# Hybrid layer: SSD and attention branches, gated mixing, and routed experts

A Trainium2 kernel in Tile, and a series of changes to it. Each change is traced through the code, then its result is given.

The kernel projects 256 tokens through column blocks of `w_in`, with each weight split into a high and a low part so that three TensorE products stand for one fp32 product. `tick` advances a clock after each block. `later` files small pieces of work for a coming clock, and the generators `prep`, `ssd`, `attention` and `gated` run in between as side tasks that wait through `need`. Weight splits, activations and expert tiles share the ten 16 KiB slots of `gran`, while smaller tags such as `w1` and `w4` have four slots each and PSUM has eight banks. The two branches are merged, mixed and normalised, and tokens are then routed to experts through one-hot matmuls; semaphores generated from reads and writes in code order keep the engines in step.

## The inputs

The reference program's inputs, by name, type and shape:

~~~text
x: float32 [1, 256, 1024]
w_in: float32 [1, 1024, 8736]
conv_w: float32 [1, 4, 3072]
conv_b: float32 [1, 3072]
dt_bias: float32 [1, 32]
a_log: float32 [1, 32]
d_skip: float32 [1, 32]
ssm_norm_w: float32 [1, 2048]
w_ssm_out: float32 [1, 2048, 1024]
attn_sinks: float32 [1, 16]
w_attn_out: float32 [1, 1024, 1024]
b_gates: float32 [1, 2048]
w_mix_out: float32 [1, 1024, 1024]
ln1_g: float32 [1, 1024]
ln1_b: float32 [1, 1024]
w_router: float32 [1, 1024, 32]
b_router: float32 [1, 32]
w_gate_up: float32 [1, 32, 1024, 2048]
b_gate_up: float32 [1, 32, 2048]
w_down: float32 [1, 32, 1024, 1024]
b_down: float32 [1, 32, 1024]
ln2_g: float32 [1, 1024]
ln2_b: float32 [1, 1024]
~~~

## The kernel

This version passes the check below. Parts that the changes do not touch are left out, as marked.

~~~python
import math
from contextlib import ExitStack
import concourse.bass as bass
import concourse.tile as tile
from concourse import mybir
from concourse._compat import with_exitstack
F = mybir.dt.float32
R = mybir.dt.float32r
I32 = mybir.dt.int32
AF = mybir.ActivationFunctionType
OP = mybir.AluOpType
AX = mybir.AxisListType
P = 128
D = 1024
NT = 256
KD = D // P
DI = 2048
NH = 32
NG = 4
NE = 32
CAP = 64
ALPHA = 2.0 ** 0.25
OFF_Z, OFF_XBC, OFF_DT, OFF_Q, OFF_K, OFF_V, OFF_G = 0, 2048, 5120, 5152, 6176, 6432, 6688
NEG = -1.0e30
NPAIR = 10
AH = 9
EXP_LN = "natural_log_exp_and_others"
EXP_TANH = "exp_and_others"
SILU = "silu_and_others"
OVER, AL = 27, 7
BIAS = 12 * 18 + 4
DT, DD, DE = 2, 6, 2
D3 = 4
L1 = 2
LG, LS = 1, 1
R1, R2 = 2.0, 2.0
SIDE = {"bank": 4, "xe": 1, "w4": 4}
TB = {"w1": 4, "w2": 3, "w4": 4}
@with_exitstack
def hybrid_layer(ctx, tc, x, w_in, conv_w, conv_b, dt_bias, a_log, d_skip, norm_w, w_ssm_out,
                 sinks, w_attn_out, b_gates, w_mix, ln1_g, ln1_b, w_router, b_router,
                 w_gate_up, b_gate_up, w_down, b_down, ln2_g, ln2_b, out, cap=CAP):
    nc = tc.nc
    ctx.enter_context(tc.manual_schedule())
    const = ctx.enter_context(tc.tile_pool(name="const", bufs=1))
    gran = ctx.enter_context(tc.tile_pool(name="gran", bufs=NPAIR))
    dram = ctx.enter_context(tc.tile_pool(name="dram", bufs=1, space=bass.MemoryType.DRAM))
    lone = ctx.enter_context(tc.tile_pool(name="lone", bufs=1))
    psum = ctx.enter_context(tc.tile_pool(name="psum", bufs=8, space=bass.MemoryType.PSUM))
    def ptile(name, dt=F):
        return gran.tile([P, 4096], dt, name=name, tag="g")
    def pair(name, dt=F):
        t = ptile(name, dt)
        return t[:, 0:2048], t[:, 2048:4096]
    def bank(name):
        return psum.tile([P, 512], F, name=name, tag="bank")
    def act(o, i, func=AF.Copy, **kw):
        return nc.scalar.activation(o, i, func, **kw)
    def tt(o, a, b, op):
        return nc.vector.tensor_tensor(o, a, b, op=op)
    def ts(o, a, s1, s2, op0, op1=None):
        if op1 is None:
            return nc.vector.tensor_scalar(o, a, s1, None, op0=op0)
        return nc.vector.tensor_scalar(o, a, s1, s2, op0=op0, op1=op1)
    def stt(o, a, s, b, op0, op1, **kw):
        return nc.vector.scalar_tensor_tensor(o, a, s, b, op0=op0, op1=op1, **kw)
    def mm(o, l, r, start, stop):
        return nc.tensor.matmul(o, l, r, start=start, stop=stop)
    def rows(ap, n, off=0):
        return bass.AP(tensor=ap.tensor, offset=ap.offset + off, ap=[[0, P], [1, n]])
    def sub_lo(lo, src, hi):
        tt(lo, src, hi.bitcast(F), OP.subtract)
    stream = []
    def add(ap, b):
        stream.append((ap, b))
    def w_cols(w, k0, nk, c0, nb):
        return w[0, k0 * P:(k0 + nk) * P, c0:c0 + nb].rearrange("(k p) n -> p k n", p=P)
    st = {"dma": 0, "split": 0, "la": 1}
    raws, splits = {}, {}
    single = lone.tile([P, 2048], F, name="single")
    ring = pair("ring")
    early, used, turn_ = {}, [-1, -1], [0]
    def load_raw(i, t):
        ap, nb = stream[i]
        t3 = t.rearrange("p (k n) -> p k n", n=nb)
        nk = 2048 // nb // len(halves(i))
        for k in range(len(halves(i))):
            nc.sync.dma_start(t3[:, k * nk:k * nk + nk], ap[:, k * nk:k * nk + nk])
        raws[i] = t
    def prefetch_raw():
        while st["dma"] < S_E:
            i = st["dma"]
            if i not in early:
                if used[turn_[0]] >= st["split"]:
                    break
                load_raw(i, ring[turn_[0]])
                used[turn_[0]] = i
                turn_[0] ^= 1
            st["dma"] += 1
    def load_early(*idx):
        for i, t in zip(idx, pair("ring")):
            early[i] = t
            load_raw(i, t)
    moe = [0]
    def prefetch(upto):
        while moe[0] < min(upto, len(stream) - S_E):
            m = moe[0]
            ap, nb = stream[S_E + m]
            t = ptile(f"w{m}").rearrange("p (k n) -> p k n", n=nb)
            last = S_E + m == len(stream) - 1
            for ks in (slice(0, 2), slice(2, 3), slice(3, 4)) if last else (slice(0, 4096 // nb),):
                nc.sync.dma_start(t[:, ks], ap[:, ks])
            raws[S_E + m] = t
            moe[0] += 1
    def halves(i):
        return [slice(0, 1024), slice(1024, 2048)] if i == 0 else [slice(0, 2048)]
    clock, due = [0], {}
    def later(d, fn):
        due.setdefault(clock[0] + d, []).append(fn)
    def run_due():
        for t in sorted(t for t in due if t <= clock[0]):
            for fn in due.pop(t):
                fn()
    def weights(i):
        prefetch_raw()
        split_ahead(i)
        prefetch_raw()
        nb = stream[i][1]
        return tuple(t.rearrange("p (k n) -> p k n", n=nb) for t in splits.pop(i))
    def expert_weights(n):
        m = n // 2
        prefetch(m + 1 + st["ahead"])
        t = raws[S_E + m]
        nk = t.shape[1] // 2
        return t[:, nk * (n % 2):nk * (n % 2) + nk].rearrange("p k (h n) -> p (k h) n", n=1024)
# ... lines 136 to 149 left out
    def add_in(off, n):
        for j in range(n):
            add(w_cols(w_in, 0, 8, off + 256 * j, 256), 256)
    ORDER = ([("k", 0), ("v", 0)] + [("c", j) for j in (8, 9, 10, 11)]
# ... lines 154 to 162 left out
    S_AO = len(stream)
    for j in range(4):
        add(w_cols(w_attn_out, 0, 8, 256 * j, 256), 256)
    S_SO = len(stream)
# ... lines 167 to 169 left out
    S_MIX = len(stream)
# ... lines 171 to 173 left out
    S_E = len(stream)
# ... lines 175 to 183 left out
    work = front.enter_context(tc.tile_pool(name="work", bufs=2))
    def w1(shape, name, dt=F):
        return work.tile(shape, dt, name=name, tag="w1", bufs=TB["w1"])
    def w2(shape, name):
        return work.tile(shape, F, name=name, tag="w2", bufs=TB["w2"])
    def w4(shape, name):
        return work.tile(shape, F, name=name, tag="w4", bufs=TB["w4"])
    def sm(name, n=64, dt=F):
        return work.tile([P, n], dt, name=name, bufs=1)
    def s64(name, shape=(P, 64), dt=F):
        return work.tile(list(shape), dt, name=name, tag="s64", bufs=6)
# ... lines 195 to 204 left out
    dtb = work.tile([32, 1], F, name="dtb", bufs=1)
# ... lines 206 to 218 left out
    ident = const.tile([P, P], F, name="ident")
# ... lines 220 to 224 left out
    slt = const.tile([P, P], F, name="slt")
# ... lines 226 to 229 left out
    io64 = const.tile([P, 2, 64], F, name="io64")
# ... lines 231 to 247 left out
    left = dict(SIDE)
    def need(d, when=None, **n):
        return clock[0] + d, when, n
    def done(**n):
        for k, v in n.items():
            left[k] += v
    def start(d, *gens):
        later(d, lambda: tasks.extend((t, next(t)) for t in gens))
# ... lines 256 to 268 left out
    def tick(end):
        clock[0] += 1
        if end:
            pend[0] = True
        else:
            run_due()
            side()
    def side():
        owed[0] = min(owed[0] + st.get("rate", 0), 4)
        while owed[0] >= 1 and advance():
            owed[0] -= 1
    def mm3(o, hi, lo, s, ah, al, first=True, last=True):
        for k in range(8):
            mm(o, hi[:, k, s], ah[:, k], first and k == 0, False)
            mm(o, hi[:, k, s], al[:, k], False, False)
        for k in range(8):
            mm(o, lo[:, k, s], ah[:, k], False, last and k == 7)
    nxt = [0]
    def take():
        nxt[0] += 1
        w = weights(nxt[0] - 1)
        if pend[0]:
            pend[0] = False
            side()
        return w
    def wstat(evac, delay=1):
        hi, lo = take()
        for b in range(2):
            o = bank("ws")[:, 0:NT]
            mm3(o, hi, lo, slice(b * P, (b + 1) * P), xh, xl)
            if delay:
                later(delay, lambda b=b, o=o: evac(b, o))
            else:
                evac(b, o)
            tick(b == 1)
# ... lines 304 to 309 left out
    def dt_parts():
        act(wdth, wdt)
        sub_lo(wdtl, wdt, wdth)
    def dt_product():
        pdt = bank("pdt")
        for k in range(8):
            mm(pdt[0:32, 0:NT], wdth[:, k], xh[:, k], k == 0, False)
            mm(pdt[0:32, 0:NT], wdth[:, k], xl[:, k], False, False)
            mm(pdt[0:32, 0:NT], wdtl[:, k], xh[:, k], False, k == 7)
        pc = bank("pc")
        nc.tensor.transpose(pc[:, 0:120], cnat[0:120], ident[0:120, 0:120])
        nc.tensor.transpose(pc[:, 128:144], gnat, ident[0:16, 0:16])
        act(ccol[:, 0:120], pc[:, 0:120], scale=0.5)
        act(gcol, pc[:, 128:144], scale=0.5)
        ts(dtT, pdt[0:32, 0:NT], dtb[:, 0:1], None, OP.add)
    def dt_chain():
        pdn = bank("pdn")
        for c in range(2):
# ... lines 328 to 331 left out
        act(u, dtr, AF.Abs)
        act(u, u, AF.Exp, scale=-1.0)
        act(nega, alog, AF.Exp)
        den = s64("sp_d")
        ts(den, u, 2.0, None, OP.add)
        nc.vector.reciprocal(den, den)
        s_ = s64("sp_s")
        tt(s_, u, den, OP.mult)
        s2 = s64("sp_s2")
        tt(s2, s_, s_, OP.mult)
        q_ = s64("sp_q")
        ts(q_, s2, 1.0 / 17.0, None, OP.mult)
        for n in (15, 13, 11, 9, 7, 5, 3):
            stt(q_, q_, 1.0 / n, s2, OP.add, OP.mult)
        stt(q_, q_, 1.0, s_, OP.add, OP.mult)
        ts(dtv, dtr, 0.0, None, OP.max)
        stt(dtv, q_, 2.0, dtv, OP.mult, OP.add)
        stt(av.rearrange("p (c h) -> p c h", c=2), dtv3, -1.0,
            nega[:, None, :].to_broadcast([P, 2, 32]), OP.mult, OP.mult)
    sz = pair("sz")
    BC = sz[1].rearrange("p (s g t) -> p s g t", s=2, g=4)
    qT, cb_t = pair("qcb")
    qT = qT.rearrange("p (b t) -> p b t", t=NT)
    xs = pair("xs")
    xd = pair("xd")
    def conv_block(blk, ps, dst):
        a = w1([P, NT], "cacc")
        w = [ccol[:, 24 * t + blk:24 * t + blk + 1] for t in range(4)]
        act(a, ps, AF.Identity, scale=w[3], bias=ccol[:, 96 + blk:97 + blk])
        def taps():
            for t in (2, 1, 0):
                n = NT - (3 - t)
                stt(a[:, 3 - t:], ps[:, 0:n], w[t], a[:, 3 - t:], OP.mult, OP.add)
        later(1, taps)
        later(2, lambda: act(dst, a, AF.Tanh))
        later(3, lambda: stt(dst, dst, 1.0, a, OP.add, OP.mult))
    def x_natural(j, xc):
        for c in range(2):
            pb = bank(f"xb{j}_{c}")
            for b in range(2):
                nc.tensor.transpose(pb[:, b * P:(b + 1) * P], xc[:, b, c * P:(c + 1) * P], ident)
            pv4 = pb[:, 0:256].rearrange("p (h d) -> p h d", d=64)
            hs = slice(4 * j, 4 * j + 4)
            cs = slice(256 * j, 256 * j + 256)
            tt(xs[c][:, cs].rearrange("p (h d) -> p h d", d=64), pv4,
               dtv3[:, c, hs].unsqueeze(2).to_broadcast([P, 4, 64]), OP.mult)
            tt(xd[c][:, cs].rearrange("p (h d) -> p h d", d=64), pv4,
               dsk[:, hs].unsqueeze(2).to_broadcast([P, 4, 64]), OP.mult)
    def conv(j):
        xc = w2([P, 2, NT], "xc") if j < 8 else None
        def ev(b, ps):
            if j >= 8:
                s, g = divmod(2 * j + b - 16, 4)
                conv_block(2 * j + b, ps, BC[:, s, g])
            else:
                conv_block(2 * j + b, ps, xc[:, b])
                if b:
                    later(5, lambda: x_natural(j, xc))
        wstat(ev, 0)
    cb_t = cb_t.rearrange("p (s g t) -> p s g t", s=4, g=4)
    Bn, cbm, c1 = cb_t[:, 0], [cb_t[:, 1], cb_t[:, 2]], cb_t[:, 3]
    eac, dte = sm("eac", 32), sm("dte", 32)
    ready = set()
    def prep():
        for c in range(2):
            yield need(1, bank=1)
            cs = slice(c * P, (c + 1) * P)
            pb = bank(f"cb{c}").rearrange("p (g t) -> p g t", g=4)
            for g in range(4):
                mm(pb[:, g], BC[:, 0, g, cs], BC[:, 1, g, cs], True, True)
            tt(cbm[c], pb, tle[:, None, :].to_broadcast([P, 4, P]), OP.mult)
            done(bank=1)
        yield need(1, bank=1)
        pb = bank("bnat").rearrange("p (g t) -> p g t", g=4)
        for g in range(4):
            nc.tensor.transpose(pb[:, g], BC[:, 0, g, 0:P], ident)
        act(Bn, pb)
        act(c1, BC[:, 1, :, P:2 * P])
        done(bank=1)
    acn = sm("acn")
    accd = dram.tile([64, P], F, name="accd")
    def decays():
        pa = bank("pacum")
        for c in range(2):
            mm(pa[:, 32 * c:32 * c + 32], tle, av[:, 32 * c:32 * c + 32], True, True)
        mm(pa[:, 64:96], tgt, av[:, 0:32], True, True)
        act(acn, pa[:, 0:64])
        act(eac, pa[:, 32:64], AF.Exp)
        act(dte, pa[:, 64:96], AF.Exp)
    def decay_rows():
        pr = bank("acT")
        nc.tensor.transpose(pr[0:64, 0:P], acn, ident)
        acT = w1([64, P], "acT")
        act(acT, pr[0:64, 0:P])
        nc.scalar.dma_start(accd, acT)
    def ssd(c, g):
        gcs = slice(512 * g, 512 * g + 512)
        yield need(0, w4=1, xe=1 - c)
        E = w4([P, 8, P], "E")
        r = 32 * c + 8 * g
        nc.gpsimd.dma_start(E, accd[r:r + 8].unsqueeze(0).to_broadcast([P, 8, P]))
        if c == 0:
            xe = w2([P, 512], "xe")
            nc.gpsimd.tensor_tensor(xe.rearrange("p (h d) -> p h d", d=64),
                                    xs[0][:, gcs].rearrange("p (h d) -> p h d", d=64),
                                    dte[:, 8 * g:8 * g + 8].unsqueeze(2).to_broadcast([P, 8, 64]), op=OP.mult)
        yield need(DE)
        for h in range(8):
            act(E[:, h], E[:, h], AF.Relu, scale=-1.0, bias=acn[:, r + h:r + h + 1])
        act(E, E, AF.Exp, scale=-1.0)
        later(1, lambda: tt(E, E, cbm[c][:, g, None, :].to_broadcast([P, 8, P]), OP.mult))
        yield need(1, (lambda: g in ready) if c else None, bank=1)
        if c == 0:
            pst = bank(f"st{g}")
            mm(pst, Bn[:, g], xe, True, True)
        else:
            po = bank(f"yo{g}")
            mm(po, c1[:, g], xs[0][:, gcs], True, True)
            def ev():
                tt(po.rearrange("p (h d) -> p h d", d=64), po.rearrange("p (h d) -> p h d", d=64),
                   eac[:, 8 * g:8 * g + 8].unsqueeze(2).to_broadcast([P, 8, 64]), OP.mult)
                tt(xd[1][:, gcs], po, xd[1][:, gcs], OP.add)
                done(bank=1)
            later(1, ev)
        yield need(2, bank=1)
        py = bank(f"yd{c}{g}")
        for h in range(8):
            mm(py[:, 64 * h:64 * h + 64], E[:, h], xs[c][:, 512 * g + 64 * h:512 * g + 64 * h + 64], True, True)
        def add_y():
            tt(xd[c][:, gcs], py, xd[c][:, gcs], OP.add)
            done(bank=1, w4=1)
            ready.add((c, g))
            if c == 0:
                act(xs[0][:, gcs], pst)
                later(1, lambda: ready.add(g))
                done(bank=1, xe=1)
        later(1, add_y)
    kv_t = single
    kT = kv_t[:, 0:1024].rearrange("p (s b t) -> p s b t", s=2, b=2)
    vn = kv_t[:, 1024:1536].rearrange("p (c n) -> p c n", c=2)
    att = {}
    def attention(kv, b):
        ns = 1 + b
        nk = ns * P
        srcs = [1, 0] if b else [0]
        yield need(0, bank=2, w4=1)
        sc = w4([P, 4, 256], "sc")
        pbs = [bank(f"s{kv}{b}{par}").rearrange("p (h n) -> p h n", h=2) for par in range(2)]
        for pr in range(2):
            for i, src in enumerate(srcs):
                for par in range(2):
                    rs = slice(64 * par, 64 * par + 64)
                    mm(pbs[par][:, pr, i * P:(i + 1) * P], qT[rs, 2 * kv + pr, b * P:(b + 1) * P],
                       kT[rs, (kv + par) % 2, kv // 2, src * P:(src + 1) * P], True, True)
        mx, es, sums = [work.tile([P, 4], F, name=n, bufs=4) for n in ("mx", "es", "sums")]
        def masked():
            for par in range(2):
                stt(sc[:, 2 * par:2 * par + 2, 0:nk], pbs[par][:, :, 0:nk], 0.125,
                    msk[:, None, 0:nk].to_broadcast([P, 2, nk]), OP.mult, OP.add)
            sv = snk[:, 4 * kv:4 * kv + 4].rearrange("p (a b) -> p b a", b=2)
            nc.vector.tensor_reduce(mx, sc[:, :, 0:nk], op=OP.max, axis=AX.X)
            mx2 = mx.rearrange("p (b a) -> p b a", b=2)
            tt(mx2, mx2, sv, OP.max)
            tt(es.rearrange("p (b a) -> p b a", b=2), sv, mx2, OP.subtract)
            ts(mx, mx, -1.0, None, OP.mult)
            done(bank=2)
        later(1, masked)
        yield need(2)
        for h in range(4):
            act(sc[:, h, 0:nk], sc[:, h, 0:nk], AF.Exp, bias=mx[:, h:h + 1], accum_out=sums[:, h:h + 1])
        act(es, es, AF.Exp)
        def scaled():
            tt(sums, sums, es, OP.add)
            nc.vector.reciprocal(sums, sums)
            nc.gpsimd.tensor_tensor(sc[:, :, 0:nk], sc[:, :, 0:nk],
                                    sums.unsqueeze(2).to_broadcast([P, 4, nk]), op=OP.mult)
        later(1, scaled)
        yield need(D3, bank=ns)
        pts = []
        for i in range(ns):
            pb = bank(f"pt{kv}{b}{i}").rearrange("p (h t) -> p h t", h=4)
            for h in range(4):
                nc.tensor.transpose(pb[:, h], sc[:, h, i * P:(i + 1) * P], ident)
            def ev(i=i, pb=pb):
                pt = sc.rearrange("p h n -> p (h n)")[:, 512 * i:512 * i + 512].rearrange("p (h t) -> p h t", h=4)
                act(pt, pb)
                pts.append(pt)
                done(bank=1)
            later(1, ev)
        yield need(2, bank=1)
        if "h" not in att:
            att["h"], att["l"] = (t.rearrange("p (b t) -> p b t", t=NT) for t in pair("att", R))
        po = bank(f"ao{kv}{b}")[:, 0:256].rearrange("p (r t) -> p r t", r=2)
        for i, src in enumerate(srcs):
            for par in range(2):
                mm(po[64 * par:64 * par + 64], vn[:, src, 64 * kv:64 * kv + 64], pts[i][:, 2 * par:2 * par + 2],
                   i == 0, i == ns - 1)
        oh = att["h"][:, 2 * kv:2 * kv + 2, b * P:(b + 1) * P]
        ol = att["l"][:, 2 * kv:2 * kv + 2, b * P:(b + 1) * P]
        def parts_():
            act(oh, po)
            sub_lo(ol, po, oh)
            done(bank=1, w4=1)
        later(1, parts_)
    def rstd(dst, var, n, scale, eps, tag):
        v, y, t = [work.tile([P, n], F, name=x_ + tag, tag=x_, bufs=2) for x_ in ("rs_v", "rs_y", "rs_t")]
        ts(v, var, scale, eps, OP.mult, OP.add)
        act(y, v, AF.Ln)
        act(y, y, AF.Exp, scale=-0.5)
        def newton():
            tt(t, y, y, OP.mult)
            tt(t, t, v, OP.mult)
            ts(t, t, -0.5, 1.5, OP.mult, OP.add)
            tt(dst, y, t, OP.mult)
        return newton
    ss, rst = sm("ss", 8), sm("rst", 8)
    yT = {}
    def gated():
        for g in range(4):
            for c in range(2):
                yield need(0, lambda: (c, g) in ready and ("z", g) in ready)
                v, w, k = xd[c][:, 512 * g:512 * g + 512], sz[c][:, 512 * g:512 * g + 512], 4 * c + g
                stt(v, v, 0.5, w, OP.mult, OP.mult)
                later(1, lambda v=v, w=w, k=k: act(w, v, AF.Square, accum_out=ss[:, k:k + 1]))
        yield need(1)
        nwb = sz[0]
        nc.scalar.dma_start(nwb, rows(norm_w, DI))
        nc.scalar.preload_act_table_set(EXP_LN)
        rstd(rst, ss, 8, 1.0 / 512, 1e-5, "z")()
        nc.scalar.preload_act_table_set(EXP_TANH)
        yield need(1)
        for g in range(4):
            gcs = slice(512 * g, 512 * g + 512)
            if g % 2 == 0:
                yT[g // 2] = [t.rearrange("p (b t) -> p b t", t=NT) for t in pair(f"yt{g}", R)]
            for c in range(2):
                stt(xd[c][:, gcs], xd[c][:, gcs], rst[:, 4 * c + g:4 * c + g + 1], nwb[:, gcs], OP.mult, OP.mult)
            for c in range(2):
                yield need(1, bank=1)
                pb = bank(f"yt{g}{c}").rearrange("p (b t) -> p b t", b=4)
                for b in range(4):
                    nc.tensor.transpose(pb[:, b], xd[c][:, 512 * g + b * P:512 * g + (b + 1) * P], ident)
                bs, cs = slice(4 * (g % 2), 4 * (g % 2) + 4), slice(c * P, (c + 1) * P)
                yh, yl = (t[:, bs, cs] for t in yT[g // 2])
                def ev(yh=yh, yl=yl, pb=pb):
                    act(yh, pb)
                    sub_lo(yl, pb, yh)
                    done(bank=1)
                later(1, ev)
        load_early(S_MIX, S_MIX + 1)
        prefetch(1)
    def mix_loads():
        xr = single.rearrange("p (c d) -> p c d", d=D)
        nc.sync.dma_start(xr, x[0].rearrange("(c p) d -> p c d", p=P))
        lnc = [w4([P, D], n) for n in ("lng", "lnb")]
        nc.sync.dma_start(lnc[0], rows(ln1_g, D))
        nc.sync.dma_start(lnc[1], rows(ln1_b, D))
        wr3 = w1([P, 8, 32], "wr")
        nc.sync.dma_start(wr3, w_router[0].rearrange("(k p) e -> p k e", p=P))
        br = w1([P, 32], "br")
        nc.sync.dma_start(br, rows(b_router, 32))
        return xr, lnc, wr3, br
    mixin = []
    st["la"], st["rate"] = L1, R1
    gts = []
    def part_dt():
        dt_product()
        later(2, dt_chain)
        later(DD, decays)
        later(DD + 1, decay_rows)
    for kind, j in ORDER:
        if kind == "c":
            conv(j)
            if j == 11:
                start(3, prep())
            elif j < 8 and j % 2:
                start(5, ssd(0, j // 2), ssd(1, j // 2))
        elif kind == "q":
            wstat(lambda b, ps, j=j: act(qT[:, 2 * j + b], ps))
            start(2, attention(j, 0), attention(j, 1))
        elif kind == "k":
            def ev(b, ps):
                act(kT[:, 0, b], ps)
                nc.vector.tensor_copy(kT[0:64, 1, b], ps[64:128])
                nc.vector.tensor_copy(kT[64:128, 1, b], ps[0:64])
            later(1, dt_parts)
            wstat(ev)
            later(DT, part_dt)
        elif kind == "g":
            if j == 0:
                st["la"] = LG
                gts.extend(t.rearrange("p (b t) -> p b t", t=NT) for t in pair("gate"))
            if j == 2:
                mixin.extend(mix_loads())
            def ev(b, ps, j=j):
                act(gts[j // 4][:, 2 * (j % 4) + b], ps, AF.Tanh, scale=0.5,
                    bias=gcol[:, 2 * j + b:2 * j + b + 1])
            wstat(ev)
        elif kind == "v":
            hi, lo = take()
            pv = bank("pv").rearrange("p (c n) -> p c n", c=2)
            for c in range(2):
                cs = slice(c * P, (c + 1) * P)
                for k in range(8):
                    mm(pv[:, c], xh[:, k, cs], hi[:, k], k == 0, False)
                    mm(pv[:, c], xl[:, k, cs], hi[:, k], False, False)
                    mm(pv[:, c], xh[:, k, cs], lo[:, k], False, k == 7)
                if c:
                    later(1, lambda: act(vn, pv))
                tick(c == 1)
        else:
            if j == 0:
                st["rate"] = R2
                start(0, gated())
            pz = [bank(f"z{j}_{c}") for c in range(2)]
            for kh in range(2):
                hi, lo = take()
                for c in range(2):
                    cs = slice(c * P, (c + 1) * P)
                    for k in range(4):
                        kk = 4 * kh + k
                        mm(pz[c], xh[:, kk, cs], hi[:, k], kk == 0, False)
                        mm(pz[c], xh[:, kk, cs], lo[:, k], False, False)
                        mm(pz[c], xl[:, kk, cs], hi[:, k], False, kk == 7)
                    if kh:
                        def ev(c=c, j=j, pz=pz):
                            v = sz[c][:, 512 * j:512 * j + 512]
                            act(v, pz[c], AF.Tanh, scale=0.5)
                            stt(v, v, 1.0, pz[c], OP.add, OP.mult)
                        later(1, ev)
                    tick(c == 1)
            later(2, lambda j=j: ready.add(("z", j)))
    bgn = [w4([32, D], f"bgn{i}") for i in range(2)]
    for i in range(2):
        nc.sync.dma_start(bgn[i], b_gate_up[0, :, D * i:D * i + D])
    mrg = gts[1]
    for n in range(4):
        hi, lo = take()
        for b in range(2):
            ps = bank(f"ya{n}{b}")[:, 0:NT]
            mm3(ps, hi, lo, slice(b * P, (b + 1) * P), att["h"], att["l"])
            later(1, lambda ps=ps, blk=2 * n + b: stt(mrg[:, blk], gts[1][:, blk], 1.0, ps, OP.add, OP.mult))
            tick(b == 1)
    bgu = const.tile([P, 16, 32], F, name="bgu")
    def bias_cols():
        pg = bank("pgu")
        for b in range(16):
            o = 512 * (b // 4 % 2) + b % 4
            nc.tensor.transpose(pg[:, 32 * b:32 * b + 32], bgn[b // 8][:, o:o + 509:4], ident[0:32, 0:32])
        pg3 = pg.rearrange("p (b e) -> p b e", e=32)
        act(bgu[:, 0:8], pg3[:, 0:8])
        ts(bgu[:, 8:16], pg3[:, 8:16], 1.0, None, OP.add)
    mh, ml = (t.rearrange("p (b t) -> p b t", t=NT) for t in pair("m", R))
    def merge(blk, ps):
        t = w1([P, NT], "mg")
        stt(t, gts[0][:, blk], 1.0, ps, OP.add, OP.mult)
        tt(mrg[:, blk], mrg[:, blk], t, OP.add)
        act(mh[:, blk], mrg[:, blk], scale=0.5)
        stt(ml[:, blk], mrg[:, blk], 0.5, mh[:, blk].bitcast(F), OP.mult, OP.subtract)
    st["la"] = LS
    for n in range(4):
        if n == 1:
            prefetch(2)
            nc.scalar.preload_act_table_set(EXP_LN)
        ps = [bank(f"yss{n}{b}")[:, 0:NT] for b in range(2)]
        for kh in range(2):
            if n == 3 and kh == 1:
                st["la"] = 2
            hi, lo = take()
            if n == 3 and kh == 1:
                prefetch(3)
            for b in range(2):
                mm3(ps[b], hi, lo, slice(b * P, (b + 1) * P), *yT[kh], kh == 0, kh == 1)
                if kh:
                    later(1, lambda b=b, n=n, ps=ps: merge(2 * n + b, ps[b]))
                tick(b == 1)
            if n == 0 and kh == 0:
                bias_cols()
    wm = []
    pm = [[bank(f"mix{c}{hf}") for hf in range(2)] for c in range(2)]
    def mix(c, q):
        hf, kh = divmod(q, 2)
        while len(wm) <= q:
            wm.append(take())
        hi, lo = wm[q]
        cs = slice(c * P, (c + 1) * P)
        for k in range(4):
            kk = 4 * kh + k
            mm(pm[c][hf], mh[:, kk, cs], hi[:, k], kk == 0, False)
            mm(pm[c][hf], mh[:, kk, cs], lo[:, k], False, False)
            mm(pm[c][hf], ml[:, kk, cs], hi[:, k], False, kk == 7)
    xr, lnc, wr3, br = mixin
    bst = work.tile([P, 2, 2, 6], F, name="bst", bufs=1)
    def resid(c, hf):
        hs = slice(512 * hf, 512 * hf + 512)
        stt(xr[:, c, hs], xr[:, c, hs], ALPHA, pm[c][hf], OP.mult, OP.add)
        nc.vector.bn_stats(bst[:, c, hf], xr[:, c, hs])
    hn = xr
    hT = [None, None]
    po = [[None, None], [None, None]]
    gw = const.tile([P, 2, 32], F, name="gw")
    posm = const.tile([P, 2, 32], F, name="posm")
    ia = const.tile([P, P], F, name="ia")
    ones = const.tile([P, P], F, name="ones")
    lg, mk = (const.tile([P, 2, 32], F, name=n) for n in ("lg", "mk"))
    nm, sw = (const.tile([P, 2], F, name=n) for n in ("nm", "sw"))
    rp, ex = s64("rp").rearrange("p (c e) -> p c e", c=2), gw
    t8 = s64("t8")[:, 0:16].rearrange("p (c e) -> p c e", c=2)
    ts(ia, ident, ALPHA, None, OP.mult)
    nc.vector.memset(ones, 1.0)
    def norm_scale(bs, tag):
        mv = work.tile([P, 2], F, name="mv" + tag, tag="mv", bufs=2)
        nc.vector.bn_aggr(mv, bs)
        r = work.tile([P, 1], F, name="rr" + tag, tag="rr", bufs=2)
        newton = rstd(r, mv[:, 1:2], 1, 1.0, 1e-5, tag)
        return lambda: newton() or (mv[:, 0:1], r)
    def norm_half(dst, src, mean, r, gb, hs):
        stt(dst, src, mean, gb[0][:, hs], OP.subtract, OP.mult)
        stt(dst, dst, r, gb[1][:, hs], OP.mult, OP.add)
    def norm(dst, src, bs, gb, tag):
        mean, r = norm_scale(bs, tag)()
        for hf in range(2):
            hs = slice(512 * hf, 512 * hf + 512)
            norm_half(dst[:, hs], src[hf], mean, r, gb, hs)
    def turn(c):
        hT[c] = w4([P, 8, P], f"hT{c}")
        for k4 in range(2):
            pb = bank(f"ht{c}{k4}").rearrange("p (k t) -> p k t", k=4)
            for k in range(4):
                nc.tensor.transpose(pb[:, k], hn[:, c, (4 * k4 + k) * P:(4 * k4 + k + 1) * P], ident)
            act(hT[c][:, 4 * k4:4 * k4 + 4], pb)
    pl = [None, None]
    def logits(c):
        pl[c] = bank(f"lg{c}")[:, 0:32]
        for k in range(8):
            mm(pl[c], hT[c][:, k], wr3[:, k], k == 0, k == 7)
    def top(c):
        tt(lg[:, c], pl[c], br, OP.add)
        nc.vector.max(t8[:, c], lg[:, c])
        ts(nm[:, c:c + 1], t8[:, c, 0:1], -1.0, None, OP.mult)
        nc.vector.memset(t8[:, c, 4:8], 3.0e38)
        nc.vector.match_replace(rp[:, c], t8[:, c], lg[:, c], -3.0e38)
        ts(mk[:, c], rp[:, c], -2.9e38, None, OP.is_le)
    pp = bank("pos").rearrange("p (c e) -> p c e", e=32)
    G2 = const.tile([P, 2, 2, 64], F, name="G2")
    def place(c):
        mm(pp[:, c], slt, mk[:, c], c == 0, True)
        stt(posm[:, c], pp[:, c], 1.0, mk[:, c], OP.add, OP.mult)
        ts(posm[:, c], posm[:, c], -1.0, None, OP.add)
    def one_hot(j, c):
        tt(G2[:, c], io64, posm[:, c, 2 * j:2 * j + 2].unsqueeze(2).to_broadcast([P, 2, 64]), OP.is_equal)
    def soft(c):
        act(ex[:, c], lg[:, c], AF.Exp, bias=nm[:, c:c + 1])
        stt(ex[:, c], ex[:, c], 1.0, mk[:, c], OP.mult, OP.mult, accum_out=sw[:, c:c + 1])
        nc.vector.reciprocal(sw[:, c:c + 1], sw[:, c:c + 1])
        ts(gw[:, c], ex[:, c], sw[:, c:c + 1], None, OP.mult)
    def residual(c):
        for hf in range(2):
            po[c][hf] = bank(f"out{c}{hf}")
            hs = slice(512 * hf, 512 * hf + 512)
            mm(po[c][hf], ia, hn[:, c, hs], True, False)
    def first_norm(c):
        norm(hn[:, c], [xr[:, c, 0:512], xr[:, c, 512:1024]], bst[:, c].rearrange("p a b -> p (a b)"), lnc, f"l1{c}")
# ... lines 795 to 831 left out
    cnt = const.tile([1, 1], F, name="cnt")
    cnti = const.tile([1, 1], I32, name="cnti")
    gwT, bd = [], []
    def count_rows():
        mm(pp[:, 2], ones, mk[:, 0], True, False)
        mm(pp[:, 2], ones, mk[:, 1], False, True)
        nc.vector.tensor_reduce(cnt, pp[0:1, 2], op=OP.max, axis=AX.X)
        nc.vector.tensor_copy(cnti, cnt)
    def load_bd():
        bd.append(mo.tile([32, D], F, name="bd", bufs=1))
        nc.gpsimd.dma_start(bd[0], b_down[0])
    def gates_turned(n):
        pgt = bank("gwT")
        for c in range(2):
            nc.tensor.transpose(pgt[0:32, c * P:(c + 1) * P], gw[:, c], ident)
        gwT.append(mo.tile([P, NT], F, name="S", bufs=2))
        at(n + 1, lambda: act(gwT[0][0:32], pgt[0:32, 0:NT]))
    def bias_down():
        for c in range(2):
            for hf in range(2):
                mm(po[c][hf], gwT[0][0:32, c * P:(c + 1) * P], bd[0][:, 512 * hf:512 * hf + 512], False, False)
    front.close()
    mo = ctx.enter_context(tc.tile_pool(name="mo", bufs=2))
    more = ctx.enter_context(tc.tile_pool(name="more", bufs=2))
# ... lines 856 to 858 left out
    def at(n, fn, pre=True):
        events.setdefault((n, pre), []).append(fn)
    def fire(n, pre):
        for fn in events.pop((n, pre), []):
            fn()
    def gather(n, j):
# ... lines 865 to 867 left out
        XG[j] = more.tile([P, 2, 8, 64], F, name=f"xg{j}", tag="xg")
        def unit(kq, n):
            pb = bank(f"xg{j}{kq}").rearrange("p (q n) -> p q n", q=4)
            for k in range(4):
                o = 256 * (2 * kq + k // 2) + k % 2
                for c in range(2):
                    mm(pb[:, k], hn[:, c, o:o + 255:2], G2[:, c], c == 0, c == 1)
            ev = lambda: act(XG[j][:, :, 4 * kq:4 * kq + 4].rearrange("p e q s -> p q e s"),
                             pb.rearrange("p q (e s) -> p q e s", e=2))
            ev() if n is None else at(n + 1, ev)
# ... lines 878 to 882 left out
    def done_u(n, e, banks):
        gu, T = [], []
        def evac():
            for hf in range(2):
                t = mo.tile([P, 512], F, name="gu", bufs=2)
                if hf:
                    nc.vector.tensor_copy(t, banks[hf])
                else:
                    act(t, banks[hf])
                gu.append(t)
        def turned():
            g = mo.tile([P, 8, 64], F, name="hg", bufs=1)
            t = mo.tile([P, 8, 64], F, name="hl", bufs=1)
# ... lines 896 to 906 left out
        def gated_unit():
            g, t = T
            act(g, g, AF.Silu, scale=1.702)
            a = mo.tile([P, 8, 64], F, name="ac", bufs=2)
            stt(a, g, 1.0 / 1.702, t, OP.mult, OP.mult)
            acts[e] = a
            if e == NE - 1:
                nc.scalar.preload_act_table_set(EXP_LN)
# ... lines 915 to 923 left out
    def scale_rows(n, e):
        gg = [mo.tile([P, 2, 64], F, name="gg", bufs=2) for c in range(2)]
        S = mo.tile([P, NT], F, name="S", bufs=2)
        for c in range(2):
            ts(gg[c], io64, posm[:, c, e:e + 1], gw[:, c, e:e + 1], OP.is_equal, OP.mult)
        def f():
            pb = bank(f"S{e}")[:, 0:NT]
            for c in range(2):
                nc.tensor.transpose(pb[:, c * P:(c + 1) * P], gg[c], ident)
            at(n + 2, lambda: act(S, pb))
        at(n + 1, f, pre=False)
        return S
    def done_d(n, e, b_, S):
        y = mo.tile([P, 512], F, name="y", bufs=2)
        last = e == NE - 1
        def f():
            for c in range(2):
                for hf in range(2):
                    rs = slice(64 * hf, 64 * hf + 64)
                    mm(po[c][hf], S[rs, c * P:(c + 1) * P], y[rs], False, last)
# ... lines 944 to 949 left out
    def overflow():
        ns = (NT - cap) // 2
        def half(t, *shape):
            n = math.prod(shape)
            dims = " ".join("abc"[:len(shape)])
            return t[:, 0:n].rearrange(f"p ({dims}) -> p {dims}", **dict(zip("abc", shape)))
# ... lines 956 to 962 left out
        Ss = half(mo.tile([P, 512], F, name="y", bufs=2), 2, NT)
        nc.gpsimd.iota(ios, pattern=[[ns, 2], [1, ns]], base=cap, channel_multiplier=0,
                       allow_small_or_imprecise_dtypes=True)
        def big(w, c0, lhs, e):
# ... lines 967 to 978 left out
            for s in range(2):
                for hf in range(2):
                    act(ev[0:ns, s, 512 * hf:512 * hf + 512], bk[2 * s + hf][0:ns])
        def flip(o, e, bias):
            for s in range(2):
                for b4 in range(2):
                    pb = bk[2 * s + b4][:, 0:4 * ns].rearrange("p (k n) -> p k n", n=ns)
                    for b in range(4):
                        f = 512 * b4 + b
                        nc.tensor.transpose(pb[:, b], ev[0:ns, s, f:f + 509:4], ident[0:ns, 0:ns])
                    tt(o[:, s, 4 * b4:4 * b4 + 4], pb,
                       bgu[:, bias + 4 * b4:bias + 4 * b4 + 4, e:e + 1].to_broadcast([P, 4, ns]), OP.add)
# ... lines 991 to 1033 left out
    for n, (kind, e, kp) in enumerate(slots):
        fire(n, True)
        if kp == 0:
# ... lines 1037 to 1039 left out
            if kind == "d":
                S = scale_rows(n, e)
# ... lines 1042 to 1064 left out
    bs = mo.tile([P, 2, 2, 6], F, name="bs2", bufs=1)
# ... lines 1066 to 1076 left out
_INS = ['x', 'w_in', 'conv_w', 'conv_b', 'dt_bias', 'a_log', 'd_skip', 'ssm_norm_w', 'w_ssm_out', 'attn_sinks',
        'w_attn_out', 'b_gates', 'w_mix_out', 'ln1_g', 'ln1_b', 'w_router', 'b_router', 'w_gate_up', 'b_gate_up',
        'w_down', 'b_down', 'ln2_g', 'ln2_b']
_OUTS = [((1, 256, 1024), 'float32')]
def kernel(**inputs):
# ... lines 1082 to 1088 left out
    for name in _INS:
        a = _np.ascontiguousarray(inputs[name])
        arrays[f"in_{name}_dram"] = a
        args.append(nc.dram_tensor(f"in_{name}_dram", a.shape, _mybir.dt.from_np(a.dtype), kind="ExternalInput").ap())
    for i, (shape, dtype) in enumerate(_OUTS):
        dt = _mybir.dt.from_np(_np.dtype(dtype))
        args.append(nc.dram_tensor(f"out_{i}_dram", shape, dt, kind="ExternalOutput").ap())
# ... lines 1096 to 1101 left out
~~~

## The check

Each version is built for the chip and then run in the instruction-level simulator with its race detector on. The run must end, and the outputs must be finite and agree with the reference within bounds. A version can fail by a data race (a PSUM bank conflict among them), a semaphore race, a deadlock, NaN or inf, wrong values, a read of memory that it has not written, or a refusal by the build. The simulator fills memory that was never written with NaN and refuses most reads of bytes that still belong to an earlier tile. Tile gives a tile its slot at its first write; tiles of one tag take their slots in the order in which the code first writes them, while other ready work may be reordered; a deadlock over slots is found when the kernel is built.

## Change 1, to the kernel above

~~~diff
--- before.py
+++ after.py
@@ -29,7 +29,7 @@
 SILU = "silu_and_others"
 OVER, AL = 27, 7
 BIAS = 12 * 18 + 4
-DT, DD, DE = 2, 6, 2
+DT, DD, DE = 2, 4, 2
 D3 = 4
 L1 = 2
 LG, LS = 1, 1
@@ -408,7 +408,7 @@
         act(Bn, pb)
         act(c1, BC[:, 1, :, P:2 * P])
         done(bank=1)
-    acn = sm("acn")
+    acn, acneg = sm("acn"), sm("acneg")
     accd = dram.tile([64, P], F, name="accd")
     def decays():
         pa = bank("pacum")
@@ -416,6 +416,7 @@
             mm(pa[:, 32 * c:32 * c + 32], tle, av[:, 32 * c:32 * c + 32], True, True)
         mm(pa[:, 64:96], tgt, av[:, 0:32], True, True)
         act(acn, pa[:, 0:64])
+        ts(acneg, acn, -1.0, None, OP.mult)
         act(eac, pa[:, 32:64], AF.Exp)
         act(dte, pa[:, 64:96], AF.Exp)
     def decay_rows():
@@ -460,7 +461,7 @@
         def add_y():
             tt(xd[c][:, gcs], py, xd[c][:, gcs], OP.add)
             done(bank=1, w4=1)
-            ready.add((c, g))
+            print("ALLOC", "ssd", c, g, nxt[0]); ready.add((c, g))
             if c == 0:
                 act(xs[0][:, gcs], pst)
                 later(1, lambda: ready.add(g))
@@ -529,6 +530,7 @@
         oh = att["h"][:, 2 * kv:2 * kv + 2, b * P:(b + 1) * P]
         ol = att["l"][:, 2 * kv:2 * kv + 2, b * P:(b + 1) * P]
         def parts_():
+            print("ALLOC", "attn", kv, b, nxt[0])
             act(oh, po)
             sub_lo(ol, po, oh)
             done(bank=1, w4=1)
@@ -563,7 +565,7 @@
         for g in range(4):
             gcs = slice(512 * g, 512 * g + 512)
             if g % 2 == 0:
-                yT[g // 2] = [t.rearrange("p (b t) -> p b t", t=NT) for t in pair(f"yt{g}", R)]
+                print("ALLOC yt", nxt[0]); yT[g // 2] = [t.rearrange("p (b t) -> p b t", t=NT) for t in pair(f"yt{g}", R)]
             for c in range(2):
                 stt(xd[c][:, gcs], xd[c][:, gcs], rst[:, 4 * c + g:4 * c + g + 1], nwb[:, gcs], OP.mult, OP.mult)
             for c in range(2):
@@ -578,7 +580,7 @@
                     sub_lo(yl, pb, yh)
                     done(bank=1)
                 later(1, ev)
-        load_early(S_MIX, S_MIX + 1)
+        print("ALLOC", "gatedend", nxt[0]); load_early(S_MIX, S_MIX+1)
         prefetch(1)
     def mix_loads():
         xr = single.rearrange("p (c d) -> p c d", d=D)
@@ -596,7 +598,7 @@
     gts = []
     def part_dt():
         dt_product()
-        later(2, dt_chain)
+        later(1, dt_chain)
         later(DD, decays)
         later(DD + 1, decay_rows)
     for kind, j in ORDER:
~~~

The change runs dt_chain one step after dt_product, lowers DD from 6 to 4 so that decays and decay_rows run sooner, adds a tile acneg holding negated acn, and adds print calls. Two things are to be checked: whether dt_chain still writes av before decays reads it in code order, and whether w1 has a slot for acT at its new place among the cacc tiles.

`part_dt` calls `dt_product()`, then files `dt_chain` one clock ahead, `decays` four (`DD`) and `decay_rows` five. `run_due` takes due times in sorted order, so the last `stt` of `dt_chain`, which writes `av`, is issued before the `tle` and `tgt` matmuls that read it. The dependency then becomes a semaphore wait. Inside `decays`, `ts(acneg, ...)` follows `act(acn, ...)` and fills a tile of its own that nothing reads.

`TB["w1"]` is 4. `part_dt` falls due as `conv(8)` begins, and `conv(8)` to `conv(11)` span eight clocks, so `acT` lands among their eight `cacc` tiles. Each `cacc` passes through Identity, the taps, Tanh and a closing `stt`, which touch only `ps`, `ccol`, `BC` and the tile itself.

With four `cacc` tiles in the slots, `acT` waits for the oldest of those chains, whose closing `stt` is issued a clock before `acT` is written and needs neither `acT` nor `accd`. The one reader of `acT` is the DMA into `accd`, after which its slot is free for the next `cacc`. No circle of waits closes.

Verdict: it passes the check.

Result: the version passed the check.

## Change 2, on top of change 1

~~~diff
--- before.py
+++ after.py
@@ -438,9 +438,8 @@
                                     dte[:, 8 * g:8 * g + 8].unsqueeze(2).to_broadcast([P, 8, 64]), op=OP.mult)
         yield need(DE)
         for h in range(8):
-            act(E[:, h], E[:, h], AF.Relu, scale=-1.0, bias=acn[:, r + h:r + h + 1])
-        act(E, E, AF.Exp, scale=-1.0)
-        later(1, lambda: tt(E, E, cbm[c][:, g, None, :].to_broadcast([P, 8, P]), OP.mult))
+            act(E[:, h], E[:, h], AF.Exp, bias=acneg[:, r + h:r + h + 1])
+        later(1, lambda: stt(E, E, 1.0, cbm[c][:, g, None, :].to_broadcast([P, 8, P]), OP.min, OP.mult))
         yield need(1, (lambda: g in ready) if c else None, bank=1)
         if c == 0:
             pst = bank(f"st{g}")
~~~

The change replaces the Relu and negated Exp on E in ssd with one Exp per head biased by acneg, and moves the clamp to a minimum with 1.0 inside the mask multiply. Two things are to be checked: whether every unclamped Exp value in E, however large, leaves the min and cbm multiply finite and correct, and whether acneg is written before each ssd reads its column.

`E` is loaded from `accd[r:r + 8]`, so column t holds the running sum of `av` at token t, while `acneg` adds minus the sum at partition s. `av` is `-dtv` times `nega`, so for t < s the exponent is a positive sum of up to 127 steps, and no line bounds it now that the Relu is gone. The fp32 limit for Exp is about 88.7. Softplus of zero is 0.693, so 127 steps at a decay rate of 1 already give 88.0, and a head with a larger rate or step can pass the limit.

There the per-head `act` writes inf into `E`. The `OP.min` with 1.0 is a separate instruction, filed by `later(1, ...)`, and comes after the inf is stored. In plain arithmetic the min of inf and 1.0 is 1.0 and the zero of `tle` in `cbm` would erase it, but the check refuses the inf that `act` has already written.

`acneg` itself is in time: `decays` is due within the eight clocks of `conv(8)` to `conv(11)`, and `ssd` starts only from a `conv(j)` with j < 8. The Exp result in `E` is what fails.

Verdict: it produces NaN or inf.

Result: the version produced NaN or inf.

~~~text
NonfiniteError: dt.float32@E_1215_set+768:[[1024, 128], [1, 128]]_acted has 4 nonfinite elements, 0.0244140625%
~~~

## Change 3, on top of change 1

~~~diff
--- before.py
+++ after.py
@@ -408,7 +408,7 @@
         act(Bn, pb)
         act(c1, BC[:, 1, :, P:2 * P])
         done(bank=1)
-    acn, acneg = sm("acn"), sm("acneg")
+    acn = sm("acn")
     accd = dram.tile([64, P], F, name="accd")
     def decays():
         pa = bank("pacum")
@@ -416,7 +416,6 @@
             mm(pa[:, 32 * c:32 * c + 32], tle, av[:, 32 * c:32 * c + 32], True, True)
         mm(pa[:, 64:96], tgt, av[:, 0:32], True, True)
         act(acn, pa[:, 0:64])
-        ts(acneg, acn, -1.0, None, OP.mult)
         act(eac, pa[:, 32:64], AF.Exp)
         act(dte, pa[:, 64:96], AF.Exp)
     def decay_rows():
@@ -438,9 +437,9 @@
                                     dte[:, 8 * g:8 * g + 8].unsqueeze(2).to_broadcast([P, 8, 64]), op=OP.mult)
         yield need(DE)
         for h in range(8):
-            act(E[:, h], E[:, h], AF.Relu, scale=-1.0, bias=acn[:, r + h:r + h + 1])
-        act(E, E, AF.Exp, scale=-1.0)
-        later(1, lambda: tt(E, E, cbm[c][:, g, None, :].to_broadcast([P, 8, P]), OP.mult))
+            ts(E[:, h], E[:, h], acn[:, r + h:r + h + 1], 0.0, OP.subtract, OP.min)
+        later(1, lambda: act(E, E, AF.Exp))
+        later(2, lambda: tt(E, E, cbm[c][:, g, None, :].to_broadcast([P, 8, P]), OP.mult))
         yield need(1, (lambda: g in ready) if c else None, bank=1)
         if c == 0:
             pst = bank(f"st{g}")
@@ -565,7 +564,7 @@
         for g in range(4):
             gcs = slice(512 * g, 512 * g + 512)
             if g % 2 == 0:
-                print("ALLOC yt", nxt[0]); yT[g // 2] = [t.rearrange("p (b t) -> p b t", t=NT) for t in pair(f"yt{g}", R)]
+                yT[g // 2] = [t.rearrange("p (b t) -> p b t", t=NT) for t in pair(f"yt{g}", R)]
             for c in range(2):
                 stt(xd[c][:, gcs], xd[c][:, gcs], rst[:, 4 * c + g:4 * c + g + 1], nwb[:, gcs], OP.mult, OP.mult)
             for c in range(2):
@@ -697,11 +696,9 @@
             nc.scalar.preload_act_table_set(EXP_LN)
         ps = [bank(f"yss{n}{b}")[:, 0:NT] for b in range(2)]
         for kh in range(2):
+            hi, lo = take()
             if n == 3 and kh == 1:
                 st["la"] = 2
-            hi, lo = take()
-            if n == 3 and kh == 1:
-                prefetch(3)
             for b in range(2):
                 mm3(ps[b], hi, lo, slice(b * P, (b + 1) * P), *yT[kh], kh == 0, kh == 1)
                 if kh:
~~~

The change drops acneg, clamps E on the Vector engine, puts Exp and the mask multiply one and two steps later, removes prefetch(3), and sets st["la"] = 2 after take(). Two things are to be checked: whether E's mask multiply precedes the py matmuls in code order, and whether gran still frees slots for the splits and expert tiles in their new first-write order.

`ts(E[:, h], ...)` runs at some clock T and files Exp for T+1 and the `cbm` multiply for T+2. The generator then yields `need(1, ...)` and `need(2, bank=1)`, each counted from its own yield, so the `py` matmuls stand at T+3 or beyond. Ticks alternate, and one with `end` false calls `run_due()` before `side()`. Either T+2 or T+3 is such a tick, so the multiply is issued before `py`. Subtracting `acn` and taking the min with 0.0 gives the exponent that the Relu pair gave, and `acneg` had no reader.

`gran` has ten slots. At `n == 3`, `kh == 1` the tiles still needed besides splits are the gate pair, `m`, `yt2`, two rings and two expert tiles: seven, so three slots are left for splits. The last `mm3` on `yt0` is already behind. `mix` keeps four splits in `wm`; when the last of them is first written, they make at most ten with `m`, the gate pair, two rings and two expert tiles.

The third expert tile moves later too, and `expert_weights` calls `prefetch(m + 1 + st["ahead"])` before it reads `raws[S_E + m]`. Removing `prefetch(3)` only delays a first write; the later split also keeps its raw ring tile in use longer, and the count of at most ten includes both rings.

Verdict: it passes the check.

Result: the version passed the check.
